# A change to a kernel

A Trainium2 kernel in Tile. Each change is traced through the code before it is run; then its result is given, and at the end why.

## The inputs

From the reference program:

~~~python
D_MODEL = 1024
BATCH = 1
SEQ = 256
DEPTH = 2
A_HEADS = 4
A_KEY_DIM = 128
A_VAL_DIM = 128
A_KEY_WIDTH = A_HEADS * A_KEY_DIM
A_WIDTH = A_HEADS * A_VAL_DIM
HGRN_CHUNK = 64
B_WIDTH = D_MODEL - A_WIDTH
B_BLOCKS = 8
B_BLOCK_DIM = B_WIDTH // B_BLOCKS
B_CONV = 4
RG_C = 8.0
C_HEADS = 16
C_HEAD_DIM = D_MODEL // C_HEADS
Q_BLOCK = 128
D_FF = 2816
FFN_CONV = 3
EPS = 1e-6
N_EVEN = (DEPTH + 1) // 2
N_ODD = DEPTH // 2
EVEN_SIZES = (A_KEY_WIDTH, A_KEY_WIDTH, A_WIDTH, A_WIDTH, B_WIDTH, B_WIDTH)
EVEN_IN = sum(EVEN_SIZES)
ODD_SIZES = (D_MODEL, D_MODEL, D_MODEL, C_HEADS)
ODD_IN = sum(ODD_SIZES)
N_MIXERS = 2
N_EVEN_2 = (DEPTH + 1) // 2
N_ODD_2 = DEPTH // 2
MLA_HEADS = 16
QK_NOPE = 64
QK_ROPE = 32
V_DIM = 64
Q_LORA = 384
KV_LORA = 256
MLA_IN = Q_LORA + KV_LORA + QK_ROPE
ROPE_THETA = 10000.0
NEG_INF = -1e30
S5_GROUP = 16
S5_GROUPS = D_MODEL // S5_GROUP
S5_STATE = 64
DT_MIN = 0.001
DT_MAX = 0.1
N_EXPERTS = 8
TOP_K = 2
D_FF_EXPERT = 3584
def setup_inputs(seed=0):
    out = dict(first_inputs(seed))
    for name, value in second_inputs(seed + 1).items():
        if name != "x":
            out[name + "_2"] = value
    return out
def setup_inputs(seed=0):
    import zlib
    import numpy as np
    out = dict(_drawn_inputs(seed))
    spreads = {}
    factors = {'hgrn_lb_logits': 4.924,
     'rg_ba': 8.0,
     'rg_bx': 8.0,
     'ffn_conv_b': 3.364,
     'mix_norm_2': 2.893,
     'mla_q_norm_2': 8.0,
     'mla_kv_norm_2': 5.224,
     's5_lambda_re_2': 64.0,
     's5_lambda_im_2': 26.824,
     's5_log_dt_2': 39.2,
     's5_b_re_2': 59.384,
     's5_b_im_2': 50.248,
     's5_c_re_2': 29.936,
     's5_c_im_2': 51.24,
     'ffn_norm_2': 3.825}
    for name, (base, spread) in spreads.items():
        noise = np.random.default_rng([zlib.crc32(name.encode()), seed]).standard_normal(out[name].shape)
        drawn = base * np.exp(spread * noise) if base else spread * noise
        out[name] = __import__('jax').numpy.asarray(drawn.astype(out[name].dtype))
    for name, factor in factors.items():
        out[name] = (out[name] * factor).astype(out[name].dtype)
    return out
~~~

## The kernel

This version passes the check below. Parts that the changes do not touch are left out, as marked.

~~~python
import math
from contextlib import ExitStack
import numpy as np
import concourse.bass as bass
import concourse.bacc as _bacc
import concourse.tile as tile
from concourse import mybir
from concourse.bass_utils import run_bass_kernel_spmd
F32 = mybir.dt.float32
F32R = mybir.dt.float32r
BF16 = mybir.dt.bfloat16
I32 = mybir.dt.int32
# ... lines 13 to 17 left out
P = 128
T = 256
D = 1024
KC = D // P
# ... lines 22 to 29 left out
SN = T // SL
HALF = P // 2
# ... lines 32 to 51 left out
        self.parts, self.at, self.n = [], {}, 0
# ... lines 53 to 55 left out
        self.at[name] = (self.n, a.shape[1])
# ... lines 57 to 60 left out
def _kpc(w, c):
    k, n = w.shape
    return np.ascontiguousarray(w.reshape(k // P, P, n // c, c).transpose(2, 1, 0, 3))
# ... lines 64 to 76 left out
def layout(I):
# ... lines 78 to 96 left out
    pk.add("foxb", fb)
# ... lines 98 to 133 left out
    o["w_ev"] = _kpc(np.concatenate(order, axis=1), 256)
# ... lines 135 to 138 left out
        o["w_fd%d" % l] = _rows(I["ffn_w_down"][l], 2)
    w = I["odd_w_in"][0]
    o["w_oqk"] = _pairs(w[:, :1024], w[:, 1024:2048])
    o["w_ov"] = _kpc(w[:, 2048:3072], 256)
    o["w_of"] = _kpc(w[:, 3072:], 16)[0]
    o["w_oo"] = _rows(I["odd_w_out"][0], 2)
    w = I["mla_w_in_2"][0]
    o["w_mi"] = _kpc(w[:, :512], 256)
    o["w_mi2"] = _kpc(w[:, 512:], 160)[0]
    w = I["mla_w_uq_2"][0].reshape(384, 16, 96)
    w = np.concatenate(
        [w[:, :, 64:80].reshape(384, 256), w[:, :, 80:].reshape(384, 256), w[:, :, :64].reshape(384, 1024)], axis=1
    )
    o["w_uqr"] = _kpc(w[:, :512], 512)[0]
    o["w_uqn"] = _kpc(w[:, 512:], 256)
    w = I["mla_w_ukv_2"][0].reshape(256, 16, 2, 64).transpose(0, 2, 1, 3).reshape(256, 2048)
    o["w_uk"] = _kpc(w[:, :1024], 256)
    o["w_uv"] = _kpc(w[:, 1024:], 512)
# ... lines 157 to 159 left out
    o["w_s5"] = _kpc(I["s5_w_in_2"][0], 256)
# ... lines 161 to 184 left out
        self.tiles, self.per = tiles, per
# ... lines 186 to 190 left out
class Normed:
    def __init__(self, net, gain):
        self.gain, self.rb, self.early = gain, None, 3
# ... lines 194 to 200 left out
class Net:
    def __init__(self, ctx, tc, i, out, pk_at, cst_at, dbg):
# ... lines 203 to 205 left out
        pool = lambda name, bufs, **k: ctx.enter_context(tc.tile_pool(name=name, bufs=bufs, **k))
# ... lines 207 to 212 left out
        self.whi = pool("whi", 4)
        self.wlo = pool("wlo", 4)
        self.ps_acc = pool("ps_acc", 4, space=PSUM)
        self.ps_g = pool("ps_g", 2, space=PSUM)
# ... lines 217 to 227 left out
        self.before = self.cp.tile([P, P], BF16, name="before")
# ... lines 229 to 251 left out
    def g(self, name, c=None):
        a, n = self.pk_at[name]
        return self.pkt[:, a : a + n] if c is None else self.pkt[:, a + c : a + c + 1]
    def nm(self, s):
        self.n += 1
        return "%s_%d" % (s, self.n)
    def tl(self, pool, tag, shape, dt=F32, bufs=None):
        return pool.tile(shape, dt, tag=tag, name=self.nm(tag), bufs=bufs)
    def dump(self, name, ap):
# ... lines 261 to 267 stand in the diff
        n = int(np.prod(shape[1:]))
        if raw is None:
            if self.lent and self.turn_no == len(self.raws) - 1:
                pool, tag, bufs = self.lent.pop(0)
            else:
                self.turn_no += 1
                pool, tag, bufs = self.raws[self.turn_no % len(self.raws)], "raw", None
            raw = self.tl(pool, tag, [P, n], bufs=bufs)
            flat = view
            if len(shape) == 3:
                flat = view.rearrange("p a b -> p (a b)")
            elif len(shape) == 4:
                flat = view.rearrange("p a b c -> p (a b c)")
            nc.sync.dma_start(raw, flat)
        pieces = min(d for d in range(1, shape[1] + 1) if shape[1] % d == 0 and n // d <= 1024)
        his, los = [], []
        m, per = n // pieces, shape[1] // pieces
        for q in range(pieces):
            src = raw[:, q * m : (q + 1) * m]
            if q in whole:
                his.append(src.rearrange("p (a b) -> p a b", a=per))
                los.append(None)
                continue
            hi = self.tl(self.whi, "hi", [P, m], F32R)
            lo = self.tl(self.wlo, "lo", [P, m], F32R)
            with ExitStack() as held:
                if self.hold:
                    for ins in self.hold.pop(0):
                        held.enter_context(self.tc.issue_after(ins))
                self.last_lo = self.split(hi, lo, src)
            for out, t in ((his, hi), (los, lo)):
                if len(shape) == 4:
                    t = t.rearrange("p (a b c) -> p a b c", a=per, b=shape[2])
                else:
                    t = t.rearrange("p (a b) -> p a b", a=per)
                out.append(t)
        return _Pieces(his, per), _Pieces(los, per)
    def mm3(self, out, a, b, start, stop):
        (ah, al), (bh, bl) = a, b
        self.mm(out, ah, bh, start, False)
        self.mm(out, ah, bl, False, False)
        self.mm(out, al, bh, False, stop)
    def fm_tile(self, w, x, ms, kc=KC, ps=None):
        if ps is None:
            ps = self.tl(self.ps_g, "g", [P, len(ms), T])
        for n, m in enumerate(ms):
            for k in range(kc):
                self.mm3(
                    ps[:, n, :],
                    (m(w[0], k), m(w[1], k)),
                    (x[0][:, k, :], x[1][:, k, :]),
                    k == 0,
                    k == kc - 1,
                )
        return ps
    def fm_tiles(self, ws, x, ms):
        pss = [self.tl(self.ps_g, "g", [P, len(ms), T]) for _ in ws]
        for k in range(KC):
            for w, ps in zip(ws, pss):
                for n, m in enumerate(ms):
                    self.mm3(
# ... lines 329 to 332 left out
                        k == KC - 1 and n == len(ms) - 1,
                    )
        return pss
    def split(self, hi, lo, src):
        self.last_hi = self.nc.scalar.activation(hi, src, AF.Copy)
# ... lines 338 to 341 left out
        hi = self.tl(pool, "xh", [P, n, T], F32R, bufs=1)
# ... lines 343 to 359 left out
    def rstd(self, sums, warm=False):
# ... lines 361 to 366 left out
        self.normed = [first.ins, last.ins]
# ... lines 368 to 370 left out
        self.nc.scalar.activation(d, after, AF.Abs_reciprocal_sqrt, bias=self.eps, scale=0.0)
    def column(self, row, pool=None):
        ps = self.tl(self.ps_m, "m", [P, 2])
# ... lines 374 to 378 left out
    def wide(self, row, n, rows=P):
        return row[:rows].rearrange("p (o t) -> p o t", o=1).to_broadcast([rows, n, T])
# ... lines 381 to 391 left out
    def order(self, inst, before):
        self.tc.add_manual_dep(
            inst.ins,
            before.ins.name,
# ... lines 396 to 398 left out
    def feed_split(self, h, c):
        nc = self.nc
        x = self.x[:, c, :]
        hi = nc.scalar.activation(h.hi[:, c, :], x, AF.Copy, scale=self.g(h.gain, c))
# ... lines 403 to 405 left out
        nc.vector.scalar_tensor_tensor(
            h.lo[:, c, :], x, self.g(h.gain, c), h.hi[:, c, :].bitcast(F32), op0=ALU.mult, op1=ALU.subtract
        )
    def feed_sum(self, h, c):
# ... lines 410 to 413 left out
        if c == KC - 1:
            h.rb = self.rstd(h.sums)
# ... lines 416 to 419 left out
    def postnorm_add(self, acc, gain, nxt):
        with self.tc.tile_pool(name="pn", bufs=4, reuse_waits="tile") as pn, self.tc.high_priority():
            return self.postnorm_add_(pn, acc, gain, nxt)
    def postnorm_add_(self, pn, acc, gain, nxt):
# ... lines 424 to 438 left out
        rb = self.rstd(sums, True)
# ... lines 440 to 466 left out
    def even_consts(self):
# ... lines 468 to 472 left out
        z, s, s2, sp = (self.tl(tmp, n, [P, 4]) for n in ("spz", "sps", "sp2", "sp"))
# ... lines 474 to 496 left out
    def even_mix(self, ev):
# ... lines 498 to 528 left out
        ps = [fm(0)]
# ... lines 530 to 540 left out
        after = self.tc.issue_after
        for t in range(2):
            qs = q_t[:, 2 * t : 2 * t + 2, :]
            late = normed(2 + t, qs)
# ... lines 545 to 549 left out
        nc.vector.tensor_copy(self.before, self.c("before"))
# ... lines 551 to 562 left out
        nc.scalar.activation(b, b, AF.Exp, scale=-1.0)
# ... lines 564 to 596 left out
        for hp in range(2):
            ps = self.tl(self.ps_acc, "acc", [P, 2, 2, P])
            for j in range(2):
                hd = 2 * hp + j
                for tt in range(2):
                    sl = slice(tt * P, (tt + 1) * P)
# ... lines 603 to 628 left out
        on = big([P, 2, 4, P])
# ... lines 630 to 673 left out
        oa = big()
# ... lines 675 to 708 left out
    def log1p(self, out, z, s, s2):
        nc = self.nc
        nc.vector.tensor_scalar(s, z, 2.0, None, op0=ALU.add)
        nc.vector.reciprocal(s, s)
        nc.vector.tensor_tensor(s, s, z, op=ALU.mult)
        nc.vector.tensor_tensor(s2, s, s, op=ALU.mult)
        nc.vector.tensor_scalar(out, s2, 2.0 / 15.0, 2.0 / 13.0, op0=ALU.mult, op1=ALU.add)
        for k in (11, 9, 7, 5, 3, 1):
            nc.vector.tensor_tensor(out, out, s2, op=ALU.mult)
            nc.vector.tensor_scalar(out, out, 2.0 / k, None, op0=ALU.add)
        nc.vector.tensor_tensor(out, out, s, op=ALU.mult)
    def ffn(self, h, w_up, w_down, act, side={}):
        i = self.i
        with self.tc.tile_pool(name="ff", bufs=2, reuse_waits="tile") as ff:
            early = self.tl(self.ps_acc, "acc", [P, 2, T]) if h.early > 3 else None
            acc = self.acc_banks()
            held = {}
            def downs(t):
                w = self.weights(i[w_down][t])
                self.down(acc, w, [held.pop(2 * t), held.pop(2 * t + 1)], t == 0, t == NFF // 2 - 1)
            ms = [lambda t, k, m=m: t[:, k, m, :] for m in range(2)]
            pss = []
            if h.early > 3:
                pss = self.fm_tiles([self.weights(i[w_up][j]) for j in range(2)], h, ms)
                pss.append(self.fm_tile(self.weights(i[w_up][2]), h, ms, ps=early))
            for j in range(NFF):
                ps = pss.pop(0) if pss else self.fm_tile(self.weights(i[w_up][j]), h, ms)
# ... lines 736 to 741 left out
                held[j] = (ah, al)
                if j in side:
                    with self.tc.issue_after(last.ins):
# ... lines 745 to 749 left out
    def conv_ffn(self, l, h, nxt, side={}):
        nc = self.nc
        def act(ff, j, ps):
            hr = self.tl(ff, "hr", [P, 2, T])
            nc.vector.tensor_tensor(hr, ps, self.wide(h.rb, 2), op=ALU.mult)
# ... lines 755 to 775 left out
    def swiglu(self, h, nxt, side={}):
        nc = self.nc
        def act(ff, j, ps):
            hr = self.tl(ff, "hr", [P, 2, T])
            nc.vector.tensor_tensor(hr, ps, self.wide(h.rb, 2), op=ALU.mult)
# ... lines 781 to 786 left out
    def plain_add(self, acc, nxt):
        with self.tc.high_priority():
# ... lines 789 to 796 left out
    def attend_probs(self, ap, qa, ka, kd, hd, f):
        nc = self.nc
        sc = self.tl(self.ps_acc, "acc", [P, 384])
        q, k = qa[:kd, hd, :], ka[:kd, hd, :]
# ... lines 801 to 814 left out
        nc.scalar.activation(p[:, 0:128], sc[:, 0:128], AF.Exp, bias=mx[:, 0:1], scale=sf[0], accum_out=sm[:, 0:1])
        nc.scalar.activation(p[:, 128:384], sc[:, 128:384], AF.Exp, bias=mx[:, 1:2], scale=sf[1], accum_out=sm[:, 1:2])
# ... lines 817 to 819 left out
        for t, sl in ((0, slice(0, 128)), (1, slice(128, 384))):
            nc.vector.tensor_scalar(p[:, sl], p[:, sl], sm[:, t : t + 1], None, op0=ALU.mult)
        return p
    def attend_values(self, ap, vt, j, po, ps):
        nc = self.nc
        pts = []
        for p in ps:
# ... lines 827 to 830 left out
            nc.scalar.activation(pts[-1], pt, AF.Copy)
# ... lines 832 to 840 left out
    def attend_pairs(self, ap, qa, ka, vt, kd, o, f=None):
        held = {}
        def step(j):
            if j < KC:
                held[j] = [self.attend_probs(ap, qa, ka, kd, hd, f) for hd in (2 * j, 2 * j + 1)]
            if j - 1 in held:
                po = self.tl(self.ps_g, "g", [P, T])
                self.attend_values(ap, vt, j - 1, po, held.pop(j - 1))
                self.split(o[0][:, j - 1, :], o[1][:, j - 1, :], po)
        return step
    def out_proj(self, acc, name, o, t):
        w = self.weights(self.i[name][t])
        self.down(acc, w, [tuple(a[:, k, :] for a in o) for k in (2 * t, 2 * t + 1)], t == 0, t == 3)
    def fox(self, h):
        nc = self.nc
        i = self.i
        with self.tc.tile_pool(name="fx", bufs=2, reuse_waits="tile") as ap:
            qa = self.tl(ap, "qa", [66, 16, T], bufs=1)
            ka = self.tl(ap, "ka", [66, 16, T], bufs=1)
            vt = self.tl(ap, "vt", [P, 2, D], bufs=1)
            nc.gpsimd.memset(qa[64:66], 1.0)
            nc.gpsimd.memset(ka[64:66], 1.0)
            w = self.weights(i["w_of"])
            fl = self.tl(self.ps_g, "g", [16, T])
            wv = self.weights(i["w_ov"][0])
            v0 = self.tl(self.ps_g, "g", [P, 2, 256])
            def values(ps, w, tt, k, start, stop):
                self.mm3(
                    ps[:, tt, :],
                    tuple(a[:, k, tt * P : (tt + 1) * P] for a in h),
                    tuple(a[:, k, :] for a in w),
# ... lines 872 to 874 left out
            for k in range(KC):
                self.mm3(fl, tuple(a[:, k, :] for a in w), tuple(a[:, k, :] for a in h), k == 0, k == KC - 1)
# ... lines 877 to 880 left out
            z = self.tl(ap, "fz", S, bufs=1)
            s1 = self.tl(ap, "fs1", S, bufs=1)
            s2 = self.tl(ap, "fs2", S, bufs=1)
            lp = self.tl(ap, "flp", S, bufs=1)
# ... lines 885 to 902 stand in the diff
                if t > 0:
                    w = self.weights(i["w_ov"][t])
                    pool, tag = (self.ps_acc, "acc") if t == 1 else (self.ps_g, "g")
                    ps = self.tl(pool, tag, [P, 2, 256])
                    for tt in range(2):
                        for k in range(KC):
                            values(ps, w, tt, k, k == 0, k == KC - 1)
                for tt in range(2):
                    nc.scalar.activation(vt[:, tt, t * 256 : (t + 1) * 256], ps[:, tt, :], AF.Copy, scale=rc[:, tt : tt + 1])
            o = self.xpair("att")
# ... lines 913 to 919 stand in the diff
                    nc.vector.tensor_tensor(ka[0:64, 2 * j + b, :], ps[r, 1, :], h.rb[r], op=ALU.mult)
                if j >= 1:
                    step(j - 1)
            step(KC - 1)
# ... lines 924 to 928 left out
    def rint_sub(self, out, v, t):
        nc = self.nc
        M = 12582912.0
        nc.vector.tensor_scalar(t, v, M, M, op0=ALU.add, op1=ALU.subtract)
        nc.vector.tensor_tensor(out, v, t, op=ALU.subtract)
    def turns(self, out, ang, shape, hi_terms=4, lo_terms=3):
        nc = self.nc
        mk = lambda n, dt=F32: self.tl(self.tmp, "tn" + n, shape, dt, bufs=1)
        hi, lo, v, t, f = mk("h"), mk("l"), mk("v"), mk("t"), mk("f")
        nc.vector.tensor_scalar(hi.bitcast(I32), ang.bitcast(I32), -4096, None, op0=ALU.bitwise_and)
        nc.vector.tensor_tensor(lo, ang, hi, op=ALU.subtract)
# ... lines 940 to 967 left out
    def rope_tables(self):
        nc = self.nc
        self.rope = []
        for f in range(2):
            ps = self.tl(self.ps_m, "m", [P, T])
            for t in range(2):
                rep = self.tl(self.tmp, "rrep", [P, 8, 16], bufs=1)
                nc.vector.tensor_copy(
                    rep,
                    self.angles[:, f, 16 * t : 16 * t + 16].rearrange("p (o r) -> p o r", o=1).to_broadcast([P, 8, 16]),
                )
                self.mm(ps[:, t * P : (t + 1) * P], rep.rearrange("p a b -> p (a b)"), self.ident, True, True)
# ... lines 980 to 986 stand in the diff
        t1 = self.tl(ap, tag, S)
        t2 = self.tl(ap, tag, S)
# ... lines 989 to 997 stand in the diff
        scale = 1.0 / math.sqrt(96.0)
        with self.tc.tile_pool(name="ml", bufs=2, reuse_waits="tile") as ap:
            qa = self.tl(ap, "qa", [96, 16, T], bufs=1)
            ka = self.tl(ap, "ka", [96, 16, T], bufs=1)
            vt = self.tl(ap, "vt", [P, 2, D], bufs=1)
            c = self.xpair("lat", 5)
            fs = []
            def lat(ps, m):
                q = m < 3
                if m in (0, 3):
                    fs.append(self.sums())
                sq = self.sq_tile()
                nc.scalar.activation(sq[:, 0, :], ps, AF.Square)
                self.mm(fs[-1], self.ones, sq[:, 0, :], m in (0, 3), m in (2, 4))
                g = self.g("qn", m) if q else self.g("kvn", m - 3)
                nc.scalar.activation(c[0][:, m, :], ps, AF.Copy, scale=g)
                nc.vector.scalar_tensor_tensor(
                    c[1][:, m, :], ps, g, c[0][:, m, :].bitcast(F32), op0=ALU.mult, op1=ALU.subtract
                )
                if m in (2, 4):
                    v = self.tl(ap, "lv", [P, T], bufs=1)
                    t = self.tl(ap, "lt", [P, T], bufs=1)
                    y = self.tl(ap, "ly%d" % m, [P, T], bufs=1)
                    nc.vector.tensor_tensor(t, h.rb, h.rb, op=ALU.mult)
                    nc.vector.scalar_tensor_tensor(v, fs[-1], 1.0 / (384 if q else 256), t, op0=ALU.mult, op1=ALU.mult)
                    nc.vector.tensor_scalar(v, v, EPS, None, op0=ALU.add)
                    nc.scalar.activation(y, v, AF.Abs_reciprocal_sqrt)
                    self.newton(y, v, t)
                    nc.vector.tensor_tensor(y, y, h.rb, op=ALU.mult)
                    fs[-1] = y
            pss = self.fm_tiles(
                [self.weights(i["w_mi"][t]) for t in range(2)],
                h,
                [lambda t, k, m=m: t[:, k, m * P : (m + 1) * P] for m in range(2)],
            )
            for t, ps in enumerate(pss):
# ... lines 1034 to 1050 stand in the diff
            nc.sync.dma_start(kd2, kro)
            for b in range(2):
                nc.sync.dma_start(
# ... lines 1054 to 1082 stand in the diff
                for tt in range(2):
                    ps = self.tl(self.ps_g, "g", [P, 512])
                    for k in range(2):
                        self.mm3(
                            ps,
                            tuple(a[:, k, tt * P : (tt + 1) * P] for a in ckv),
                            tuple(a[:, k, :] for a in w),
# ... lines 1090 to 1092 left out
                    nc.scalar.activation(vt[:, tt, n * 512 : (n + 1) * 512], ps, AF.Copy, scale=rkv[:, tt : tt + 1])
            o = self.xpair("att")
            step = self.attend_pairs(ap, qa, ka, vt, 96, o, rq)
            for t in range(4):
                wq = self.weights(i["w_uqn"][t])
                wk = self.weights(i["w_uk"][t])
                pq = self.fm_tile(wq, c, ms((0, 1)), 3)
                pk = self.fm_tile(wk, ckv, ms((0, 1)), 2)
                for m in range(2):
                    for b in range(2):
                        hd = 4 * t + 2 * m + b
                        r = slice(64 * b, 64 * b + 64)
                        nc.scalar.activation(qa[0:64, hd, :], pq[r, m, :], AF.Copy)
                        nc.vector.tensor_tensor(ka[0:64, hd, :], pk[r, m, :], fkv[r], op=ALU.mult)
# ... lines 1107 to 1115 left out
    def acc_exp(self, out, v, shape):
# ... lines 1117 to 1122 left out
        nc.vector.tensor_scalar(n, n, M, None, op0=ALU.subtract)
# ... lines 1124 to 1131 left out
    def cmul(self, outr, outi, ar, ai, br, bi, shape, pool, conj=False, im=None):
# ... lines 1133 to 1138 left out
        nc.vector.tensor_tensor(outr, t1, t2, op=ALU.add if conj else ALU.subtract)
# ... lines 1140 to 1143 left out
        im.tensor_tensor(outi, t3, t4, op=ALU.subtract if conj else ALU.add)
    def s5_coeffs(self):
# ... lines 1146 to 1172 left out
        nc.vector.tensor_scalar(am, a[:, 0, 0, :], 1.0, None, op0=ALU.subtract)
# ... lines 1174 to 1180 left out
        self.et = self.tc.dram_tile([8, P, 4, 2, P], F32, name="s5et")
        self.fd = self.tc.dram_tile([8, P, 2, 4, SL, 32], F32, name="s5fd")
    def s5_tables(self, pool, work):
# ... lines 1184 to 1197 left out
        def level(m, part, parts):
            n = 32 // parts
            js = slice(n * part, n * part + n)
            bc = lambda a: a[:, js].rearrange("p (j o) -> p j o", o=1).to_broadcast([P, n, m])
# ... lines 1202 to 1212 left out
        def small(*ms):
            for m in ms:
# ... lines 1215 to 1226 left out
    def s5_unit(self, pool, c):
# ... lines 1228 to 1231 left out
        co = lambda t, n: t[:, j].rearrange("p (j o) -> p j o", o=1).to_broadcast([P, 4, n])
        ap = lambda k, n: (co(self.apow[:, k, 0, :], n), co(self.apow[:, k, 1, :], n))
        fl = lambda t: t.rearrange("p j k h -> p j (k h)")
        halves = [slice(64 * b, 64 * b + 64) for b in range(2)]
        g = self.tl(pool, "gg", [P, 2, 4, SL, 16])
        gr, gi = g[:, 0], g[:, 1]
        self.cmul(
            gr[:, :, 3, :],
# ... lines 1240 to 1253 left out
        hr, hn = h[:, 0], h[:, 1]
# ... lines 1255 to 1280 left out
        ps = self.tl(self.ps_m, "m", [P, SL, 16])
# ... lines 1282 to 1300 left out
    def s5_units(self, pool, cs, steps=()):
        held = {}
# ... lines 1303 to 1311 left out
    def s5(self, h):
        nc = self.nc
        i = self.i
        with self.tc.tile_pool(name="s5", bufs=2, reuse_waits="tile") as sp:
# ... lines 1316 to 1320 left out
            nc.gpsimd.tensor_tensor(
                skip,
                self.g("s5d").rearrange("p (c o) -> p c o", o=1).to_broadcast(S),
                self.c("dmask").rearrange("p (c o) -> p c o", c=1).to_broadcast(S),
# ... lines 1325 to 1327 left out
            ms = [lambda t, k, m=m: t[:, k, m * P : (m + 1) * P] for m in range(2)]
            def project(t, ps):
                for m in range(2):
                    nc.vector.tensor_tensor(
                        u[:, 2 * t + m],
                        ps[:, m].rearrange("p (n s) -> p s n", s=SL),
                        h.rb.rearrange("p (n s) -> p s n", s=SL),
                        op=ALU.mult,
                    )
            def regroup(t):
                cs = slice(2 * t, 2 * t + 2)
                U = self.tl(sp, "U", [P, 2, 4, SN])
                with self.tc.issue_after(self.last_hi.ins):
                    for q in range(SL):
                        for j in range(4):
                            nc.scalar.activation(
                                U[32 * q : 32 * q + 32, :, j, :], u[32 * j : 32 * j + 32, cs, q, :], AF.Copy
                            )
                return U
            def inner(c, ks, first, last):
                if "W%d" % c not in pcs:
                    W = self.tl(sp, "W", [P, SL, P], bufs=4)
                    nc.gpsimd.tensor_tensor(
                        W.rearrange("p k (g o) -> p k g o", g=8),
                        self.kk[:, c].rearrange("p k (x o) -> p k x o", x=1).to_broadcast([P, SL, 8, 16]),
                        self.c("gmask").rearrange("p (x g o) -> p x g o", x=1, g=8).to_broadcast([P, SL, 8, 16]),
# ... lines 1354 to 1375 left out
            def recur(c, pe):
                js = slice(4 * c, 4 * c + 4)
                bc = lambda t: t[:, js].rearrange("p (o j) n -> p o j n", o=1).to_broadcast(S)
                cs, sn = bc(self.cosn), bc(self.sinn)
                ro = self.tl(sp, "ro", [P, 4, SN])
                nc.gpsimd.tensor_copy(ro, self.rho[:, js].rearrange("p (j o) -> p j o", o=1).to_broadcast([P, 4, SN]))
                nc.gpsimd.memset(ro[:, :, 0:1], 0.0)
# ... lines 1383 to 1387 left out
                for ri, op in ((0, ALU.add), (1, ALU.subtract)):
                    nc.vector.tensor_tensor(t1[:, ri, :, hi], t1[:, ri, :, hi], t2[:, ri, :, hi], op=op)
                    nc.vector.tensor_tensor_scan(
                        z[:, ri].rearrange("p j n -> p (j n)"),
                        ro.rearrange("p j n -> p (j n)"),
# ... lines 1393 to 1402 left out
                nc.vector.tensor_tensor(X[:, 0], t3[:, 0], t4[:, 0], op=ALU.subtract)
# ... lines 1404 to 1434 left out
            ws = [self.weights(i["w_s5"][t]) for t in range(2)]
            for t, ps in enumerate(self.fm_tiles(ws, h, ms)):
                project(t, ps)
            for t in range(2, 4):
                w = self.weights(i["w_s5"][t])
                Us[t - 2] = regroup(t - 2)
                project(t, self.fm_tile(w, h, ms))
# ... lines 1442 to 1444 left out
            for c in range(KC):
                with ExitStack() as held:
                    if last is not None:
                        held.enter_context(self.tc.issue_after(last.ins))
# ... lines 1449 to 1456 left out
                with self.tc.issue_after(last.ins):
# ... lines 1458 to 1465 left out
    def glu(self, gp, y):
        nc = self.nc
        rt = self.rt
        wr = self.tl(gp, "wr", [P, KC, 8])
        nc.gpsimd.dma_start(wr, self.i["w_rt"])
        gr = self.tl(gp, "gr", [P, D], bufs=1)
        nc.gpsimd.dma_start(gr, self.i["mgn"].to_broadcast([P, D]))
        gain = self.g("ffnn1").rearrange("p (k e) -> p k e", e=1).to_broadcast([P, KC, 8])
        nc.gpsimd.tensor_tensor(wr, wr, gain, op=ALU.mult)
        hh = self.tl(rt, "hth", [P, 2, D], F32R)
        hl = self.tl(rt, "htl", [P, 2, D], F32R)
        xo = self.x.rearrange("p (q a) t -> p q a t", a=2)
        lp = self.tl(self.ps_acc, "acc", [P, 2, 8])
        ss = self.tl(self.ps_m, "m", [P, 2])
        def token_major(p):
            ps = self.tl(self.ps_acc, "acc", [P, 2, 2, P])
            for t in range(2):
                for c in range(2):
                    nc.tensor.transpose(ps[:, t, c, :], self.x[:, 2 * p + c, t * P : (t + 1) * P], self.ident)
            sl = slice(2 * p * P, 2 * p * P + 2 * P)
# ... lines 1486 to 1497 stand in the diff
                self.mm(lp[:, t, :], x[:, t * P : (t + 1) * P], wr[:, j, :], j == 0 and t == 0, j == KC - 1 and t == 1)
            sq = self.tl(gp, "sq", [P, T], bufs=2)
            nc.scalar.activation(sq, x, AF.Square)
            for t in range(2):
# ... lines 1502 to 1506 left out
        ms = [lambda t, k, m=m: t[:, k, m, :] for m in range(2)]
        pss = self.fm_tiles([self.weights(self.i["w_gl"][j]) for j in range(2)], y, ms)
        for j in range(KC):
            ps = pss.pop(0) if pss else self.fm_tile(self.weights(self.i["w_gl"][j]), y, ms)
# ... lines 1511 to 1518 left out
        return self.route(gp, lp, ss, hh, hl, xo)
    def route(self, gp, lg, ss, hh, hl, xo):
# ... lines 1521 to 1524 left out
        eq, oh1, oh2, lg2 = mk("eq"), mk("o1"), mk("o2"), mk("l2")
        m, ix = mk("m", [P, 2, 2]), mk("ix", [P, 2, 1])
        io = self.c("iota")[:, 0:8].rearrange("p (t e) -> p t e", t=1).to_broadcast(S)
        def first(oh, src, n):
            nc.vector.tensor_reduce(m[:, :, n : n + 1], src, axis=AX.X, op=ALU.max)
            nc.vector.tensor_tensor(eq, src, m[:, :, n : n + 1].to_broadcast(S), op=ALU.is_lt)
            nc.vector.scalar_tensor_tensor(eq, eq, 8.0, io, op0=ALU.mult, op1=ALU.add)
            nc.vector.tensor_reduce(ix, eq, axis=AX.X, op=ALU.min)
            nc.vector.tensor_tensor(oh, io, ix.to_broadcast(S), op=ALU.is_equal)
        first(oh1, lg, 0)
        nc.vector.scalar_tensor_tensor(lg2, oh1, -3.0e38, lg, op0=ALU.mult, op1=ALU.add)
# ... lines 1536 to 1542 stand in the diff
        self.mm(ps[:, 2, :], self.onesb, selb[:, 1, :], False, False)
        self.mm(ps[:, 0, :], self.before, selb[:, 0, :], False, False)
        self.mm(ps[:, 1, :], self.before, selb[:, 1, :], False, False)
        self.mm(ps[:, 1, :], self.onesb, selb[:, 0, :], False, True)
        seats, rank = self.ranked(gp, mk, ps[:, 2, :])
        nc.vector.scalar_tensor_tensor(pos, ps[:, 0:2, :], 1.0, sel, op0=ALU.add, op1=ALU.mult)
        nc.vector.tensor_scalar(pos, pos, 1.0, None, op0=ALU.subtract)
# ... lines 1550 to 1555 stand in the diff
            self.seated(gp, seats, combp[:, :, :, 0], comb[:, :, :, 0])
            nc.vector.tensor_copy(combp[:, :, :, 1], comb[:, :, :, 1])
        return hh, hl, xo, posp, combp, (pos, comb, rank, who, most)
    def ranked(self, gp, mk, cnt):
        nc = self.nc
        S = [P, 8, 8]
        row = lambda t: t.rearrange("p (a e) -> p a e", a=1).to_broadcast(S)
        col = lambda t: t.rearrange("p (a e) -> p a e", e=1).to_broadcast(S)
# ... lines 1564 to 1572 left out
    def seated(self, gp, seats, out, src):
        S = [P, 2, 8, 8]
        t = self.tl(gp, "seat", S, bufs=1)
        self.nc.vector.tensor_tensor(
            t,
            seats.rearrange("p (o a) e -> p o a e", o=1).to_broadcast(S),
            src.rearrange("p t (o e) -> p t o e", o=1).to_broadcast(S),
# ... lines 1580 to 1582 left out
    def names(self, gp, mk, seats, cnt):
        nc = self.nc
        S = [P, 8, 8]
        row = lambda t: t.rearrange("p (a e) -> p a e", a=1).to_broadcast(S)
# ... lines 1587 to 1596 left out
        nc.vector.tensor_scalar(n2[:, :, 0], n2[:, :, 0], float(HALF), None, op0=ALU.subtract)
# ... lines 1598 to 1602 left out
    def gates(self, mk, S, ss, m, oh1, oh2):
# ... lines 1604 to 1606 left out
        nc.vector.tensor_tensor(g[:, :, 1:2], m[:, :, 1:2], m[:, :, 0:1], op=ALU.subtract)
        for t in range(2):
            nc.scalar.activation(g[:, t, 1:2], g[:, t, 1:2], AF.Exp, scale=rc[:, t : t + 1])
# ... lines 1610 to 1613 left out
        nc.vector.tensor_tensor(oh1, oh1, g[:, :, 0:1].to_broadcast(S), op=ALU.mult)
        nc.vector.tensor_tensor(oh2, oh2, g[:, :, 1:2].to_broadcast(S), op=ALU.mult)
        nc.vector.tensor_tensor(comb[:, :, :, 0], oh1, oh2, op=ALU.add)
        nc.vector.tensor_copy(comb[:, :, :, 1], rc.rearrange("p (t e) -> p t e", e=1).to_broadcast(S))
        return comb
    def expert_picks(self, mp, e0, pos, kinds):
# ... lines 1620 to 1623 left out
        for b, small in enumerate(kinds):
            at = pos[:, :, e0 + b : e0 + b + 1]
            if small:
                S = [P, 2, 2, HALF]
                out = pe[:, :, b, :].rearrange("p t (a j) -> p t a j", a=2)
                io = self.c("iota")[:, 0:HALF].rearrange("p (a b j) -> p a b j", a=1, b=1).to_broadcast(S)
                at = at.rearrange("p t (a b) -> p t a b", a=1).to_broadcast(S)
                xg.append(self.tl(mp, "xgs", [P, KC, P], F32R, bufs=2))
            else:
                S = [P, 2, P]
                out = pe[:, :, b, :]
                io = self.c("iota").rearrange("p (a j) -> p a j", a=1).to_broadcast(S)
                at = at.to_broadcast(S)
# ... lines 1637 to 1639 left out
    def expert_gather(self, picks, r, q):
        nc = self.nc
        pe, xg, kinds = picks
        for part, src in enumerate(r[:2]):
            ps = self.tl(self.ps_m, "m", [P, 2, 2, P])
            for c in range(2):
                cc = 2 * q + c
                for t in range(2):
                    self.mm(
                        ps[:, c, 0 : len(kinds)], src[:, t, cc * P : (cc + 1) * P], pe[:, t], t == 0, t == 1
                    )
            for e, small in enumerate(kinds):
                if small:
                    sl = slice(HALF * part, HALF * part + HALF)
                    dst, src_ = xg[e][:, 2 * q : 2 * q + 2, sl], ps[:, :, e, sl]
                else:
                    dst, src_ = xg[e][:, part, 2 * q : 2 * q + 2, :], ps[:, :, e, :]
                if part == 0:
                    nc.scalar.activation(dst, src_, AF.Copy)
                else:
                    nc.vector.tensor_copy(dst, src_)
    def expert_spread(self, mp, picks, e0, comb):
# ... lines 1662 to 1664 left out
        for e in range(len(picks[2])):
# ... lines 1666 to 1672 left out
            nc.scalar.activation(pet, ps[:, 0:2, :], AF.Copy)
# ... lines 1674 to 1682 left out
    def expert_ffn(self, mp, small, first, e, xg, gs, hooks, final):
        nc = self.nc
        i = self.i
        py = [self.tl(self.ps_g, "g", [P, 512]) for _ in range(2)]
        hts = {}
        def downs(c):
            ht = hts.pop(c)
            for q in range(2):
                w = self.weights(i["w_md"][e, 2 * c + q])
# ... lines 1692 to 1694 left out
                for kk, n in order:
                    f = 4 * c + 2 * q + kk
                    ws = tuple(a[:, kk, 512 * n : 512 * n + 512] for a in w)
                    if small:
                        self.mm_small(py[n], ht[:, 2 * q + kk, :], ws, f == 0, f == 27)
                    else:
                        self.mm3(py[n], tuple(a[:, 2 * q + kk, :] for a in ht), ws, f == 0, f == 27)
        after = self.tc.issue_after
        pend = None
        def turned(c, pt):
# ... lines 1705 to 1772 left out
    def expert_scatter(self, mp, y, pet, xo, ss=None):
# ... lines 1774 to 1784 left out
    def experts(self, mp, r, out):
        nc = self.nc
        xo = r[2]
# ... lines 1788 to 1816 left out
    def leftover(self, mp, r, out):
        nc = self.nc
        xo = r[2]
# ... lines 1820 to 1825 left out
        nc.vector.tensor_scalar(base, base, float(P), None, op0=ALU.add)
# ... lines 1827 to 1854 left out
def mixers(n, tc, upto):
# ... lines 1856 to 1872 left out
    with tc.tile_pool(name="s5p", bufs=1, reuse_waits="tile") as sp:
# ... lines 1874 to 1881 left out
    with tc.tile_pool(name="s5t", bufs=2, reuse_waits="tile") as st:
        with tc.tile_pool(name="s5p", bufs=1, reuse_waits="tile") as sp:
# ... lines 1884 to 1888 left out
def dense(ctx, n, tc, upto):
# ... lines 1890 to 1894 left out
    n.rt = ctx.enter_context(tc.tile_pool(name="rt", bufs=1, side="right", reuse_waits="tile"))
    n.tmp = n.rt
    rm = ctx.enter_context(tc.tile_pool(name="rawm", bufs=RAWS, side="right", reuse_waits="tile"))
    n.ry = ctx.enter_context(tc.tile_pool(name="ry", bufs=1, side="right", reuse_waits="tile"))
    with tc.tile_pool(name="gl", bufs=2, reuse_waits="tile") as gp:
# ... lines 1900 to 1911 left out
def kernel(**I):
    I = {k: np.asarray(v) for k, v in I.items()}
    arrays, pk_at, cst_at = layout(I)
    nc = _bacc.Bacc("TRN2", target_bir_lowering=False, num_devices=1)
    ins = {
# ... lines 1917 to 1925 left out
~~~

## The check

Each version is built for the chip and then run in the instruction-level simulator with its race detector on. The run must end, and the outputs must be finite and agree with the reference within bounds. A version can fail by a data race, a semaphore race, a deadlock, NaN or inf, wrong values, a read of memory that it has not written, or a refusal by the build. The simulator fills memory that was never written with NaN and refuses most reads of bytes that still belong to an earlier tile. Tile gives a tile its slot at its first write; tiles of one tag take their slots in the order in which the code first writes them, while other ready work may be reordered; a deadlock over slots is found when the kernel is built. The race detector takes semaphore waits and drains, with what follows from them, as order. Queue order serves between TensorE's matmuls and transposes, except in the row-tile case below; on another engine it does not order a compute instruction's write after an earlier compute instruction's read, whatever the distance. It also counts as data races, when nothing orders them, two engines on one PSUM bank and 32-partition quadrant, reads included; two matmuls from different row tiles of one tiling mode into one bank and quadrant; and two Pool instructions in which different Q7 cores both read or both write the same 16 partitions, the cores being counted from each operand's start partition. A wait on an engine's compute instruction covers its earlier compute instructions. Most reads of SBUF or PSUM bytes last written under another tensor's name are refused, padding included.

## Change 1, to the kernel above

~~~diff
--- before.py
+++ after.py
@@ -261,7 +261,8 @@
         if name in self.dbg:
             self.nc.sync.dma_start(self.dbg[name], ap)
     def mm(self, out, lhsT, rhs, start, stop):
-        return self.nc.tensor.matmul(out, lhsT, rhs, start=start, stop=stop)
+        self.last_mm = self.nc.tensor.matmul(out, lhsT, rhs, start=start, stop=stop)
+        return self.last_mm
     def weights(self, view, raw=None, whole=()):
         nc = self.nc
         shape = list(view.shape)
@@ -885,18 +886,19 @@
             one = self.tl(ap, "fone", S, bufs=1)
             cc = self.tl(ap, "fcc", [16, 2, T], bufs=1)
             nc.gpsimd.memset(one, 1.0)
-            nc.vector.tensor_tensor(f, fl, h.rb[:16], op=ALU.mult)
-            nc.vector.tensor_scalar(f, f, self.g("foxb")[:16], None, op0=ALU.add)
-            nc.vector.scalar_tensor_tensor(z, f, -1.0, f, op0=ALU.mult, op1=ALU.min)
-            nc.scalar.activation(z, z, AF.Exp)
-            self.log1p(lp, z, s1, s2)
-            nc.vector.scalar_tensor_tensor(f, f, 0.0, lp, op0=ALU.min, op1=ALU.subtract)
-            nc.vector.tensor_tensor_scan(cc[:, 0, :], one, f, 0.0, op0=ALU.mult, op1=ALU.add)
-            nc.vector.tensor_scalar(cc[:, 1, :], cc[:, 0, :], -1.0, None, op0=ALU.mult)
-            cd = self.tc.dram_tile([16, 2, T], F32, name="foxc")
-            nc.sync.dma_start(cd, cc)
-            nc.sync.dma_start(qa[64:65], cd[:, 0, :].rearrange("(o h) t -> o h t", o=1))
-            nc.sync.dma_start(ka[65:66], cd[:, 1, :].rearrange("(o h) t -> o h t", o=1))
+            with self.tc.high_priority():
+                nc.vector.tensor_tensor(f, fl, h.rb[:16], op=ALU.mult)
+                nc.vector.tensor_scalar(f, f, self.g("foxb")[:16], None, op0=ALU.add)
+                nc.vector.scalar_tensor_tensor(z, f, -1.0, f, op0=ALU.mult, op1=ALU.min)
+                nc.scalar.activation(z, z, AF.Exp)
+                self.log1p(lp, z, s1, s2)
+                nc.vector.scalar_tensor_tensor(f, f, 0.0, lp, op0=ALU.min, op1=ALU.subtract)
+                nc.vector.tensor_tensor_scan(cc[:, 0, :], one, f, 0.0, op0=ALU.mult, op1=ALU.add)
+                nc.vector.tensor_scalar(cc[:, 1, :], cc[:, 0, :], -1.0, None, op0=ALU.mult)
+                cd = self.tc.dram_tile([16, 2, T], F32, name="foxc")
+                nc.sync.dma_start(cd, cc)
+                nc.sync.dma_start(qa[64:65], cd[:, 0, :].rearrange("(o h) t -> o h t", o=1))
+                nc.sync.dma_start(ka[65:66], cd[:, 1, :].rearrange("(o h) t -> o h t", o=1))
             rc = self.column(h.rb)
             for t in range(4):
                 ps = v0
@@ -913,7 +915,10 @@
             step = self.attend_pairs(ap, qa, ka, vt, 66, o)
             for j in range(KC):
                 w = self.weights(i["w_oqk"][j])
-                ps = self.fm_tile(w, h, [lambda t, k, m=m: t[:, k, m, :] for m in range(2)])
+                with ExitStack() as held:
+                    if j == 2:
+                        held.enter_context(self.tc.issue_after(self.last_mm.ins))
+                    ps = self.fm_tile(w, h, [lambda t, k, m=m: t[:, k, m, :] for m in range(2)])
                 for b in range(2):
                     r = slice(64 * b, 64 * b + 64)
                     nc.vector.scalar_tensor_tensor(qa[0:64, 2 * j + b, :], ps[r, 0, :], 0.125, h.rb[r], op0=ALU.mult, op1=ALU.mult)
@@ -980,7 +985,7 @@
             tab = self.act.tile([P, T], F32, name="rope%d" % f, bufs=1)
             nc.vector.tensor_copy(tab, ps)
             self.rope.append(tab)
-    def rotate(self, ap, tag, n, rows, a, b, oa, ob):
+    def rotate(self, ap, tag, n, rows, a, b, oa, ob, then=None):
         nc = self.nc
         S = [rows, n, T]
         sn, cs = (self.wide(t, n, rows) for t in self.rope)
@@ -989,9 +994,13 @@
         nc.vector.tensor_tensor(t1, a, cs, op=ALU.mult)
         nc.vector.tensor_tensor(t2, b, sn, op=ALU.mult)
         nc.vector.tensor_tensor(oa, t1, t2, op=ALU.subtract)
+        if then:
+            then(0)
         nc.vector.tensor_tensor(t1, b, cs, op=ALU.mult)
         nc.vector.tensor_tensor(t2, a, sn, op=ALU.mult)
         nc.vector.tensor_tensor(ob, t1, t2, op=ALU.add)
+        if then:
+            then(1)
     def mla(self, h):
         nc = self.nc
         i = self.i
@@ -1034,17 +1043,28 @@
                 for m in range(2):
                     lat(ps[:, m, :], 2 * t + m)
             w = self.weights(i["w_mi2"])
-            ps = self.fm_tile(w, h, [lambda t, k: t[:, k, 0:P]])
-            lat(ps[:, 0, :], 4)
             kp = self.tl(self.ps_g, "g", [32, T])
             for k in range(KC):
                 self.mm3(kp, tuple(a[:, k, P:160] for a in w), tuple(a[:, k, :] for a in h), k == 0, k == KC - 1)
+            wr = self.weights(i["w_uqr"])
+            ms = lambda r: [lambda t, k, m=m: t[:, k, m * P : (m + 1) * P] for m in r]
+            pa = self.fm_tile(wr, c, ms((0, 1)), 3)
+            pb = self.fm_tile(wr, c, ms((2, 3)), 3)
             kps = self.tl(ap, "kps", [32, T], bufs=1)
             nc.vector.tensor_tensor(kps, kp, h.rb[:32], op=ALU.mult)
             kd1 = self.tc.dram_tile([32, T], F32, name="kpe1")
             nc.sync.dma_start(kd1, kps)
             kab = self.tl(ap, "kab", [16, 2, T], bufs=1)
             nc.sync.dma_start(kab, kd1.rearrange("(b r) t -> r b t", b=2))
+            ab = self.tl(ap, "cg", [P, 2, 2, T])
+            ro = self.tl(ap, "cg", [P, 2, 2, T])
+            qd = [self.tc.dram_tile([P, 2, T], F32, name="qpe%d" % b) for b in range(2)]
+            with self.tc.high_priority():
+                nc.scalar.activation(ab[:, 0], pa, AF.Copy)
+                nc.scalar.activation(ab[:, 1], pb, AF.Copy)
+                self.rotate(
+                    ap, "cgt", 2, P, ab[:, 0], ab[:, 1], ro[:, 0], ro[:, 1], lambda b: nc.sync.dma_start(qd[b], ro[:, b])
+                )
             kro = self.tl(ap, "kro", [16, 2, T], bufs=1)
             self.rotate(ap, "rt", 1, 16, kab[:, 0:1, :], kab[:, 1:2, :], kro[:, 0:1, :], kro[:, 1:2, :])
             kd2 = self.tc.dram_tile([16, 2, T], F32, name="kpe2")
@@ -1054,29 +1074,20 @@
                     ka[64 + 16 * b : 80 + 16 * b],
                     kd2[:, b, :].rearrange("r (o t) -> r o t", o=1).to_broadcast([16, 16, T]),
                 )
+            for b in range(2):
+                for a in range(2):
+                    nc.sync.dma_start(
+                        qa[64 + 16 * b : 80 + 16 * b, 8 * a : 8 * a + 8, :],
+                        qd[b][:, a, :].rearrange("(h r) t -> r h t", r=16),
+                    )
+            ps = self.fm_tile(w, h, [lambda t, k: t[:, k, 0:P]])
+            lat(ps[:, 0, :], 4)
             fq, fkv = fs
             rkv = self.column(fkv)
             rq = self.column(fq)
             nc.vector.tensor_scalar(rq, rq, scale, None, op0=ALU.mult)
-            w = self.weights(i["w_uqr"])
-            ms = lambda r: [lambda t, k, m=m: t[:, k, m * P : (m + 1) * P] for m in r]
-            pa = self.fm_tile(w, c, ms((0, 1)), 3)
-            pb = self.fm_tile(w, c, ms((2, 3)), 3)
-            ab = self.tl(ap, "cg", [P, 2, 2, T])
-            nc.scalar.activation(ab[:, 0], pa, AF.Copy)
-            nc.scalar.activation(ab[:, 1], pb, AF.Copy)
-            ro = self.tl(ap, "cg", [P, 2, 2, T])
-            self.rotate(ap, "cgt", 2, P, ab[:, 0], ab[:, 1], ro[:, 0], ro[:, 1])
             d = self.tl(self.tmp, "rsd", [P, 1])
             nc.scalar.activation(d, rq[:, 0:1], AF.Exp, scale=0.0)
-            qd = self.tc.dram_tile([P, 2, 2, T], F32, name="qpe")
-            nc.sync.dma_start(qd, ro)
-            for b in range(2):
-                for a in range(2):
-                    nc.sync.dma_start(
-                        qa[64 + 16 * b : 80 + 16 * b, 8 * a : 8 * a + 8, :],
-                        qd[:, b, a, :].rearrange("(h r) t -> r h t", r=16),
-                    )
             ckv = tuple(t[:, 3:5, :] for t in c)
             for n in range(2):
                 w = self.weights(i["w_uv"][n])
@@ -1486,12 +1497,17 @@
             ps = ps.rearrange("p t c k -> p t (c k)")
             nc.scalar.activation(xo[:, p], ps, AF.Copy)
             hn = self.tl(gp, "hn", [P, 2, 2 * P], bufs=2)
-            eng = nc.gpsimd if p == 3 else nc.vector
-            eng.tensor_tensor(
-                hn, xo[:, p], gr[:, sl].rearrange("p (o k) -> p o k", o=1).to_broadcast([P, 2, 2 * P]), op=ALU.mult
-            )
-            self.turned = nc.scalar.activation(hh[:, :, sl], hn, AF.Copy)
-            eng.tensor_tensor(hl[:, :, sl], hn, hh[:, :, sl].bitcast(F32), op=ALU.subtract)
+            def high():
+                gains = gr[:, sl].rearrange("p (o k) -> p o k", o=1).to_broadcast([P, 2, 2 * P])
+                nc.vector.tensor_tensor(hn, xo[:, p], gains, op=ALU.mult)
+                self.turned = nc.scalar.activation(hh[:, :, sl], hn, AF.Copy)
+            def low():
+                nc.vector.tensor_tensor(hl[:, :, sl], hn, hh[:, :, sl].bitcast(F32), op=ALU.subtract)
+            if p < 3:
+                high()
+                low()
+            else:
+                self.late = high, low
         def summed(j):
             x = self.x[:, j, :]
             for t in range(2):
@@ -1536,7 +1552,9 @@
         first(oh2, lg2, 1)
         sel, selb = mk("sl"), self.tl(mp, "rtsb", S, BF16)
         nc.vector.tensor_tensor(selb, oh1, oh2, op=ALU.add)
-        nc.vector.tensor_tensor(sel, oh1, oh2, op=ALU.add)
+        chosen = nc.vector.tensor_tensor(sel, oh1, oh2, op=ALU.add)
+        with self.tc.issue_after(chosen.ins):
+            self.late[0]()
         pos = mk("ps")
         ps = self.tl(self.ps_g, "g", [P, 3, 8])
         self.mm(ps[:, 2, :], self.onesb, selb[:, 0, :], True, False)
@@ -1550,6 +1568,7 @@
         posp = mk("pp")
         self.routed = self.seated(gp, seats, posp, pos)
         with self.tc.issue_after(self.routed.ins):
+            self.late[1]()
             who, most = self.names(gp, mk, seats, ps[:, 2, :])
             comb = self.gates(mk, S, ss, m, oh1, oh2)
             combp = mk("cp", [P, 2, 8, 2])
~~~

### Trace

1. The diff, hunk by hunk.
- `mm`: stores the matmul in `self.last_mm` and returns it.
- `fox`, gate chain: the same lines, now under `high_priority()`. Buffers `f, z, lp, cc`, DRAM `foxc`, rows 64 of `qa` and 65 of `ka`.
- `fox`, pair loop: for `j == 2` the `fm_tile` matmuls sit under `issue_after(self.last_mm.ins)`.
- `rotate`: an optional `then(b)` after each output half.
- `mla`, first part: `fm_tile(w, ...)` and `lat(..., 4)` leave the place before `kp`. `wr = weights(i["w_uqr"])`, `pa`, `pb` come right after `kp`. `ab`, `ro` and two DRAM tiles `qpe0`, `qpe1` follow. PSUM tag "g"; weight tags "hi", "lo".
- `mla`, second part: loads of `qa` rows 64 to 95, then `ps = self.fm_tile(w, h, ...)` and `lat(ps[:, 0, :], 4)`. The old block is removed.
- `token_major`: block p = 3 is deferred as `self.late = high, low`, now on VectorE.
- `route`: `late[0]()` runs after `chosen`, `late[1]()` after `self.routed`.

2. `mm`: every caller gets the same object as before. The new attribute holds no memory.

3. `fox` gate chain. `f` and `fl` are produced before these lines, and `high_priority()` alters ranking only. The path cc, `cd`, `qa[64:65]` is unchanged and its dependencies come from the accesses. `qa[64:66]` is memset earlier in the trace, so the load of row 64 is a tracked write after write. No order is lost.

4. `fox` at j = 2. What is `last_mm`? At j = 0, `fm_tile` sets it, and no step runs. At j = 1, `fm_tile` runs, then `step(0)` calls `attend_probs` for heads 0 and 1; some of that body is left out. Whichever matmul is last, it was traced before the j = 2 tile. Can it depend on the j = 2 tile? It works on heads 0 and 1 and writes "acc" tiles, whose first writes precede. The added edge points backward in the trace, and the weight split for j = 2 is outside the block. No cycle comes from it.

5. `rotate`: `then(0)` starts a DMA of `ro[:, 0]` after `oa` is written, `then(1)` one of `ro[:, 1]` after `ob`. `t1` and `t2` are rewritten, but the DMA reads `ro`, not them. The second call, for `kro`, passes no `then`.

6. DRAM shapes: `qd[b]` is [P, 2, T] and `ro[:, b]` of [P, 2, 2, T] is [P, 2, T]. The reader takes `qd[b][:, a, :]`, 128 rows as (8 heads, 16 r), into 16 partitions by 8 heads by T. The removed `qd[:, b, a, :]` named the same elements. Both halves are written before they are read.

7. PSUM "g" in `mla`: `ps_g` has 2 buffers. The first writes come in the order pss0, pss1, kp, pa, pb, ps. kp gets pss0's slot after its three `lat` reads or fewer, pa gets pss1's. pb needs kp's slot. Does kp's reader come too late? `nc.vector.tensor_tensor(kps, kp, h.rb[:32], ...)` is traced after pb but runs on VectorE and needs only kp and `h.rb`. It is ready work, so kp is freed and pb can open. This alone does not lock.

8. Weight slots in `mla`: `self.whi = pool("whi", 4)` and `self.wlo = pool("wlo", 4)`, with tags "hi" and "lo" and no override of bufs. How many pieces does each load take?
- `w_mi2`: `_kpc(w[:, 512:], 160)[0]`. MLA_IN is 384 + 256 + 32 = 672, so 160 columns: [128, 8, 160], n = 1280. d = 1 gives 1280 > 1024; d = 2 divides 8 and gives 640. Two pieces, k 0 to 3 and k 4 to 7.
- `w_uqr`: 384 rows, 512 columns: [128, 3, 512], n = 1536. d = 1 gives 1536; d = 2 does not divide 3; d = 3 gives 512. Three pieces, one per k.
`whole` is empty in both calls, so every piece takes one "hi" and one "lo".

9. Who is alive when the third piece of `w_uqr` is split? The `w_mi2` pieces are read by kp (columns P to 160) and again by `ps = self.fm_tile(w, h, [lambda t, k: t[:, k, 0:P]])`, now below `pa` and `pb`. That loop takes k = 0..7, so both pieces stay held until it has run. Held: 2 of `w_mi2`, plus pieces 0 and 1 of `w_uqr`, makes 4 of 4. Piece 2 is a fifth tile. In the old order both uses of `w_mi2` came before `w_uqr`, so at most 3 of the new load had to coexist with pieces already spent.

10. Can another piece be freed instead? Piece 0 of `w_uqr` is read by pa (m = 0, 1, k = 0) and by pb (k = 0). In pa the loop is n outer, k inner: n = 0 goes k = 0, 1, 2, so k = 2 of n = 0 already wants piece 2, and only afterwards does n = 1 read piece 0. If the scheduler lifted the k = 0 and k = 1 matmuls of n = 1 and of pb ahead, pieces 0 and 1 could in principle end early. But these matmuls accumulate in one bank. The `start` of n = 1 falls in the same PSUM tile and bank as n = 0's open group, and same-tile writes are kept in traced order by the write-after-write dependencies. So the matmul at n = 0, k = 2 stands before n = 1, k = 0, and piece 0 cannot be released.

11. Can the second use of `w_mi2` be brought forward to release its pieces? Its output `ps` is a new "g" tile, and tiles of one tag are first written in code order: after pa and pb. With 2 buffers it needs pa or pb released. pa is released by `nc.scalar.activation(ab[:, 0], pa, AF.Copy)`, which reads the finished sum, k = 2 included; pb's reader likewise. Hence: `w_uqr` piece 2 waits for a `w_mi2` slot; that slot waits for the `ps` matmuls; `ps` waits for pa or pb; both wait for piece 2. The cycle is closed, and it holds separately for "hi" and for "lo".

12. The other weight sites, for comparison: two loads of [128, 8, 256] are 2 + 2 = 4 pieces, which fits. `w_of` is [128, 8, 16], one piece, plus two of `w_ov` is 3. Only the new place exceeds 4.

13. Correction to step 9's last sentence: in the old order the three new pieces take the two free slots plus slots freed as `w_mi2`'s reads end, with no reader of `w_mi2` left behind them. That is why it could go on.

14. `high_priority()` around the `ab` copies does not create a slot. The moved `lat(..., 4)` keeps its sum order: `fs[-1]` is still the sum begun at m = 3, and no other sum is opened between.

15. `token_major` and `route`: `hn`, `hh` and `hl` are VectorE and ScalarE operands in SBUF, legal. `late[0]` writes `hh` before `late[1]` subtracts it. Both run inside `route`, where `gp` is still open, before `return hh, hl, ...`. The `hn` tile's closure binds its own p = 3 slice `sl`. Later readers of `self.turned` in left-out lines cannot be judged. No earlier failure arises here, since the slot cycle is met while building.

16. Weighing: every other hunk closes on its printed lines. The count of 2 + 3 pieces against 4 slots, with the late second read of `w_mi2` and the full "g" tag, leaves no schedule. The forecast is a deadlock over slots found when the kernel is built.

Verdict before the run: it deadlocks (chance of passing: 3 in 100).

### Result

The version deadlocked.

~~~text
DeadlockException: Deadlock detected!
Tile hi_1326_8760 (needed by I-8762, InstActivation from kernel.py::338) is waiting for a slot of tag 'hi' of pool 'whi' (bufs=4); all of that tag's slots are held by hi_1316_8717, hi_1318_8721, hi_1322_8752, hi_1324_8756.
Tile raw_1361_8941 (needed by I-8942, InstDMACopy from kernel.py::282) is waiting for a slot of tag 'raw' of pool 'raw' (bufs=3); all of that tag's slots are held by raw_1321_8750, raw_1349_8895, raw_1354_8917.
Tile g_1339_8841 (needed by I-8842, InstMatmult from kernel.py::264) is waiting for a slot of tag 'g' of pool 'ps_g' (bufs=2); all of that tag's slots are held by g_1328_8764, g_1329_8783.
If the tiles on a line above must be live at the same time, raise bufs= for their tag or give some of them another tag.
  line 1939, in kernel: with tile.TileContext(nc) as tc:
~~~

## Trying a fix

Steps 8 to 11 hold: the four held 'hi' tiles are hi_1316 and hi_1318 of w_mi2 plus hi_1322 and hi_1324 of w_uqr; hi_1326 is the third piece. g_1328 and g_1329 are pa and pb, g_1339 is ps. The ps matmuls must precede the w_uqr load.

~~~diff
--- before.py
+++ after.py
@@ -1047,4 +1047,5 @@
             for k in range(KC):
                 self.mm3(kp, tuple(a[:, k, P:160] for a in w), tuple(a[:, k, :] for a in h), k == 0, k == KC - 1)
+            ps = self.fm_tile(w, h, [lambda t, k: t[:, k, 0:P]])
             wr = self.weights(i["w_uqr"])
             ms = lambda r: [lambda t, k, m=m: t[:, k, m * P : (m + 1) * P] for m in r]
@@ -1081,5 +1082,4 @@
                         qd[b][:, a, :].rearrange("(h r) t -> r h t", r=16),
                     )
-            ps = self.fm_tile(w, h, [lambda t, k: t[:, k, 0:P]])
             lat(ps[:, 0, :], 4)
             fq, fkv = fs
~~~

Both readers of w_mi2 now precede w_uqr, so its two slots free up for the third piece. The "g" order becomes kp, ps, pa, pb: kp is released by the kps product, ps by lat 4, pa by its copy into ab, and none of these needs pb. lat 4 stays behind the rotation. No space is added. The remaining risk is a second fault in route or in later left-out lines, hidden while the build stopped here. Chance of passing: 85 in 100.

The patched version passed the check.

The run confirms the diagnosis: the build now ends and the patched version passes in the simulator (it was not run on a chip). The patch cures the fault for the check. "The ps matmuls must precede the w_uqr load" is too strong: a second load of `w_mi2` for the late use is an alternative. It gives up the late place of the `ps` matmuls, while `lat(ps[:, 0, :], 4)` stays late.

## Why change 1 failed

The message gives the first half of the deciding rule: a tile waits while all slots of its tag are held. The other half is that a slot is held until the last access to its tile, read or write, has run; here that is a read. Before the change both uses of `w_mi2` stood above the load of `w_uqr`, and `ps` was written before `pa` and `pb`, so no reader of the old pieces waited behind the new ones.

On a chip. The build stops while the instructions are being ordered, so no program exists and nothing reaches a chip.

The trace in hindsight. The forecast was right, by the real cause. Steps 8, 9 and 11 decided it.

Step 3 is false in saying that `f` is produced before the gate chain: the chain's first line, `nc.vector.tensor_tensor(f, fl, h.rb[:16], op=ALU.mult)`, writes it. Nothing in the forecast rests on this.

Step 7 is false in "after its three `lat` reads or fewer": `pss0` gets two `lat` calls with three reads each, six in all.

Step 10 answers for `pb` with the same-bank argument, which orders matmuls within one tile and not those of `pb` behind those of `pa`. For `pa` the stated ground holds: `n = 0` and `n = 1` write different columns, but in one bank of one tile, and between two TensorE instructions there Tile gives queue order, which is enough here. That no `w_uqr` piece came free is shown by the message, which lists all four "hi" slots as held.

Step 11's claim for "lo" is not in the message. Steps 4 and 15 lean on left-out lines, so step 16 is false in saying that every other hunk closes on its printed lines. The patched version keeps the `fox`, `rotate` and `late` edits and passes, so together they hold no fault that this check finds; none was run alone.

To carry over. When a second use of a loaded weight is moved below another load, count the pieces of both loads against the pool's slots, and check whether the late use itself needs a PSUM slot that the other load's matmuls must first release.
